# Two-layer latent and context mixer with attention, recurrences and output projections

A Trainium2 kernel in Tile, and a series of changes to it. Each change is traced through the code, then its result is given.

The kernel runs two mixer layers over 1024 latent and 256 context tokens, with attention and gated recurrences between dense projections. `split` turns an fp32 operand into a high and a low F32R part, on the scalar and vector engines, and TensorE adds three products per block into PSUM. Weights and activations come from DRAM through staging tiles into small rings of slots, where a tile waits until an earlier tile of its tag has been released. In the second layer `hg_out` also builds sums over heads in `s3`, `s5` and `s6`, `y_diff` writes differences to `sy`, `s3` and `s6`, and `wo_sums` builds weight sums, so that the last product is formed from seven half-size block products. Dependencies between tiles, slot waits and a few manual edges order the engines.

## The inputs

The reference program's inputs, by name, type and shape:

~~~text
x: float32 [1, 1024, 1024]
c: float32 [1, 1024]
ctx: float32 [1, 256, 1024]
c_ctx: float32 [1024]
norm_w: float32 [2, 1024]
w_ada: float32 [2, 1024, 3072]
b_ada: float32 [2, 3072]
w_in_ab: float32 [1, 1024, 9232]
b_gate_ab: float32 [1, 16]
q_norm_a: float32 [1, 64]
k_norm_a: float32 [1, 64]
rpb_a: float32 [1, 16, 15, 31]
h_norm_b: float32 [1, 1024]
w_out_ab: float32 [1, 2048, 1024]
w_in_c: float32 [1, 1024, 10240]
lb_c: float32 [2, 2048]
h_norm_c: float32 [1, 2048]
w_out_c: float32 [1, 2048, 1024]
~~~

## The kernel

This version passes the check below. Parts that the changes do not touch are left out, as marked.

~~~python
from contextlib import ExitStack, contextmanager
from itertools import islice
import numpy as np
import concourse.bass as bass
import concourse.tile as tile
from concourse import mybir
from concourse.masks import make_identity
F32 = mybir.dt.float32
F32R = mybir.dt.float32r
U8 = mybir.dt.uint8
AF = mybir.ActivationFunctionType
ALU = mybir.AluOpType
AX = mybir.AxisListType
PSUM = bass.MemoryType.PSUM
DRAM = bass.MemoryType.DRAM
P = 128
D = 1024
KD = D // P
LAT = 1024
CTX = 256
SQ = 256
T = LAT + CTX
NT = T // P
EPS = 1e-6
NEG = -1.0e30
MLB = 11
NA_R0 = (0, 4)
NA_R = (11, 12)
NA_C0 = (0, 8, 24, 40)
NA_W = (24, 32, 32, 24)
NA_TILES = [(rt, cb) for rt in range(2) for cb in range(4)]
NA_OFF = {}
# ... lines 33 to 36 left out
NA_TOT = _o
class Prog:
# ... lines 39 to 44 left out
    def t(self, pool, shape, dt=F32, tag=None, bufs=None):
        kw = {} if bufs is None else {"bufs": bufs}
        return pool.tile(list(shape), dt, tag=tag, name=self.nm(tag), **kw)
    def scratch(self, pool, name, shape):
        return self.a["dbg_" + name] if "dbg_" + name in self.a else self.t(pool, shape, F32, name)
    def ps(self, tag, shape, bufs=None):
        n = int(np.prod(shape[1:]))
        t = self.t(self.pp, [P, 512], F32, tag, bufs)
        v = t[: shape[0], :n]
        if len(shape) == 3:
            v = v.rearrange("p (a b) -> p a b", a=shape[1])
        return v
    def split(self, hi, lo, x):
        nc = self.nc
        m = nc.scalar.copy(hi, x)
        nc.vector.tensor_tensor(out=lo, in0=x, in1=hi.bitcast(F32), op=ALU.subtract)
        return m
    def wblock(self, pool, tag, srcs, nk, n, rawp=None, rawb=3, rawt="wraw", later=None, ring=None):
        nc = self.nc
        step = max(1, 512 // n)
        ns = nk // step
        if ring:
            whole = None
            los, his = [], []
        else:
            whole = [self.t(pool, [P, ns, 512], F32R, tag + c, 1) for c in "lh"]
            los, his = [[w[:, i, :] for i in range(ns)] for w in whole]
        w = _W(his, los, step, n)
        def piece(i):
            if ring:
                pl, tg, nb = ring[i] if isinstance(ring, (list, _Late)) else (pool, tag, ring)
                los.append(self.t(pl, [P, 512], F32R, tg + "l", nb))
                his.append(self.t(pl, [P, 512], F32R, tg + "h", nb))
            rw = rawp if isinstance(rawp, list) else (rawp or self.rawp, rawb, rawt)
            raw = self.t(rw[0], [P, 512], F32, rw[2], rw[1])
            r3 = raw.rearrange("p (k f) -> p k f", f=n)
            off = 0
            for s in srcs:
                c = s.shape[1]
                self.last_dma = nc.sync.dma_start(
                    out=r3[:, :, off : off + c],
                    in_=s[i * step * P : (i + 1) * step * P].rearrange("(k p) f -> p k f", p=P),
                )
                off += c
            self.split(his[i], los[i], raw)
        for i in range(ns):
            if later is None:
                piece(i)
            else:
                later.append(lambda i=i: piece(i))
        return w
    def wring(self, srcs, n):
        return self.wblock(self.wp, "w", srcs, KD, n, self.rawp, ring=self.slabs)
    def behind(self, m, first):
        self.tc.add_manual_dep(
            m.ins, first.ins.name,
            mybir.DependencyInfo(mybir.DependencyClass.NoSync, mybir.DependencyReason.DATA),
        )
    def dense(self, ps, lh, ll, rh, rl, nk, start=True, stop=True):
        mm = self.nc.tensor.matmul
        for k in range(nk):
            mm(ps, lhsT=lh(k), rhs=rh(k), start=(start and k == 0), stop=False)
            mm(ps, lhsT=lh(k), rhs=rl(k), start=False, stop=False)
            m = mm(ps, lhsT=ll(k), rhs=rh(k), start=False, stop=(stop and k == nk - 1))
        return m
# ... lines 110 to 123 left out
    def rsqrt(self, out, ssq, mul):
        g = self.nc.gpsimd
        g.tensor_scalar(out=out, in0=ssq, scalar1=mul, scalar2=EPS, op0=ALU.mult, op1=ALU.add)
        n = out.shape[1]
        g.tensor_tensor(out=out, in0=out, in1=self.mhalf[: out.shape[0], :n], op=ALU.pow)
# ... lines 129 to 147 left out
    def ada(self, l, pool, eng):
        nc, a = self.nc, self.a
        ab = self.ab[l]
        def done(ps):
            rows = self.t(pool, [P, 512], F32, "adarow", 1)
            nc.scalar.copy(rows, ps)
            p4 = self.ps("tr", [P, 4, 8])
            pick = self.ident.rearrange("p (j r) -> p j r", r=32)[:, :, 0:2]
            for m in range(4):
                nc.tensor.matmul(p4[:, m, :], lhsT=rows[:, m * P : (m + 1) * P], rhs=pick, start=True, stop=True)
            pss = self.t(pool, [P, 16, 2], F32, "adass", 1)
            nc.vector.tensor_copy(
                pss.rearrange("p (j m) v -> p m j v", m=4), p4.rearrange("p m (j v) -> p m j v", v=2)
            )
            bias = self.badap[:, l, :].rearrange("p (s k) -> p s k", s=2)
            for v in range(2):
                add = lambda i, s: nc.vector.tensor_tensor(
                    out=ab[:, i, v, :], in0=pss[:, 8 * s : 8 * s + 8, v], in1=bias[:, s, :], op=ALU.add
                )
                add(1, 0)
                add(0, 1)
                nc.vector.scalar_tensor_tensor(
                    out=ab[:, 0, v, :], in0=ab[:, 0, v, :], scalar=1.0, in1=self.normw[:, l, :],
                    op0=ALU.add, op1=ALU.mult,
                )
        return self.ada_rows([a["wada"][l][:, 0:2048]], pool, eng, done)
    def ada_gates(self, pool, eng):
        nc, a = self.nc, self.a
        bg = self.t(pool, [P, 512], F32, "bgrow", 1)
        nc.gpsimd.memset(bg, 0.0)
        at = [(l, b, 32 * (2 * l + b)) for l in range(2) for b in range(2)]
        for l, b, r in at:
            for v in range(2):
                nc.sync.dma_start(out=bg[r + v : r + v + 1, :], in_=a["bada_g"][l : l + 1, b * 512 : (b + 1) * 512])
        def done(ps):
            nc.vector.tensor_tensor(out=bg, in0=ps, in1=bg, op=ALU.add)
            for l, b, r in at:
                nc.sync.dma_start(out=self.gated[l, :, b * 512 : (b + 1) * 512], in_=bg[r : r + 2, :])
        return self.ada_rows([a["wada"][l][:, 2048:3072] for l in range(2)], pool, eng, done)
# ... lines 187 to 194 left out
    def mod_tr(self, l, xn, tt, pool, sink):
# ... lines 196 to 199 left out
        for j in range(0, KD, g):
# ... lines 201 to 206 left out
            for jj in range(g):
                A = self.ab[l][:, 0, v, j + jj : j + jj + 1]
                B = self.ab[l][:, 1, v, j + jj : j + jj + 1]
# ... lines 210 to 215 left out
    def open_h(self, es):
        self.hpool = es.enter_context(self.tc.tile_pool(name=self.nm("hp"), bufs=1, side="right"))
# ... lines 218 to 226 left out
    def na_values(self, b, pool=None, steps=iter(())):
        c0 = b * 256
        if pool:
            self.proj_wide(2 * D + c0, lambda s: self.vd[s, c0 : c0 + 512], pool, range(NT), steps=steps)
        else:
            self.proj_out(2 * D + c0, self.vd[:, c0 : c0 + 256])
    def proj_wide(self, c0, dst, pool, order, gate=None, steps=iter(())):
        nc = self.nc
        rings = [(self.wp, "w", self.slabs)] * 6 + [(pool, "wx", 2)] * 2
        w = self.wblock(None, "w", [self.a["wab"][:, c0 : c0 + 512]], KD, 512, self.rawp, ring=rings)
        for tt in order:
# ... lines 238 to 248 left out
            for step in islice(steps, 1):
                step()
    def proj_out_tr(self, c0, dst):
        nc = self.nc
        w = self.wring([self.a["wab"][:, c0 : c0 + 256]], 256)
        for j in range(2):
            for t0, n in ((LAT, CTX), (0, 512), (512, 512)):
# ... lines 256 to 259 left out
                nc.gpsimd.dma_start(out=dst[j, :, t0 : t0 + n], in_=v)
    def proj_out(self, c0, dst, gate=None, order=range(0, NT, 2), mark=False):
        nc = self.nc
        w = self.wring([self.a["wab"][:, c0 : c0 + 256]], 256)
# ... lines 264 to 281 left out
    def filler(self):
        p = self.tc.cur_priority
        self.tc.cur_priority = p + 1000000
        yield
        self.tc.cur_priority = p
    @contextmanager
    def urgent(self):
        p = self.tc.cur_priority
        self.tc.cur_priority = p - 1000000
        yield
        self.tc.cur_priority = p
    def ml_ahead(self, part, h, pool=None, mark=False):
        i = "qkvoz".index(part)
        c0 = (4 + i) * D + h * 256
        gate = {"o": self.gate_o, "z": self.gate_z}.get(part)
        if part in "qk":
            self.proj_out_tr(c0, self.mt[4 * i + h])
        elif pool:
            order = [8, 9] + (list(range(8)) if part == "v" else [4, 3, 5, 2, 6, 1, 7, 0])
            pair = self.md[4 * (i - 2) + h : 4 * (i - 2) + h + 2]
            self.proj_wide(c0, lambda s: pair[:, s, :].rearrange("h p f -> p h f"), pool, order, gate)
        else:
            self.proj_out(c0, self.md[4 * (i - 2) + h], gate, (8, 4, 2, 6, 0), mark)
    def ml_gates(self, pool, keep, steps):
# ... lines 306 to 336 left out
        G = self.t(pool, [36, T], F32, "gt", 1)
# ... lines 338 to 345 left out
        R = self.t(pool, [P, T], F32, "gR", 1)
        nc.vector.memset(R, 0.0)
        GG = self.t(pool, [36, T], F32, "gGG", 1)
# ... lines 349 to 392 left out
    def ml_load(self, h, pool):
        nc = self.nc
        st = {"k": {}, "q": {}, "v": {}, "S": {}}
        def load(t0, order):
            q = self.rope("q", h, t0, pool, "mqT", 6)
            kT = self.rope("k", h, t0, pool, "mkT", 2)
            for i in order:
                tt, s = t0 + i, slice(i * P, (i + 1) * P)
                v = self.t(pool, [P, 258], F32, "mv", MLB)
                nc.gpsimd.memset(v[:, 256:257], 1.0)
                nc.gpsimd.memset(v[:, 257:258], 0.0)
                nc.sync.dma_start(out=v[:, 0:256], in_=self.md[h, tt * P : (tt + 1) * P, :])
                st["v"][tt] = v
                st["q"][tt] = q[:, :, s]
                p = self.ps("tr", [P, 2, P])
                for j in range(2):
                    m = nc.tensor.transpose(p[:, j, :], kT[:, j, s], self.ident)
                    if h == 0 and t0 == 8:
                        self.behind(m, self.mark)
                st["k"][tt] = self.t(pool, [P, 256], F32, "mkn", MLB)
                nc.scalar.copy(st["k"][tt].rearrange("p (j f) -> p j f", j=2), p)
                ps = self.ps("s", [P, P])
                for j in range(2):
                    nc.tensor.matmul(ps, lhsT=kT[:, j, s], rhs=q[:, j, s], start=(j == 0), stop=(j == 1))
                st["S"][tt] = self.t(pool, [P, P], F32, "mST", MLB)
                nc.scalar.copy(st["S"][tt], ps)
        parts = [(8, (0, 1)), (2, (1, 0)), (4, (0, 1)), (6, (0, 1)), (0, (1, 0))]
        return st, [lambda p=p: load(*p) for p in parts]
# ... lines 421 to 438 left out
    def ml_rec(self, h, st, pool, nxt):
        nc = self.nc
        KS = 1.0 / 16.0
        seqs = [[8, 9] + list(range(8)), [9, 8] + list(range(7, -1, -1))]
        C = [None, None]
# ... lines 444 to 458 left out
        for i in range(NT):
            for d in range(2):
# ... lines 461 to 463 left out
                E = self.t(pool, [P, P], F32, "mE", 2)
# ... lines 465 to 467 left out
                SD = self.t(pool, [P, P], F32, "mSD", 2)
# ... lines 469 to 548 left out
    def na_qk(self, p2, pool):
# ... lines 550 to 554 left out
        for tt in range(0, NT, 2):
            ps = self.ps("mm", [P, 2, 256])
            for j in range(2):
                self.proj_nat(ps[:, j, :], w, tt + j, 0, 256)
            raw = self.t(self.wp, [P, 2, 256], F32, "ev", 2)
            nc.scalar.copy(raw, ps)
            n = self.t(pool, [P, 2, 2, P], F32, "aqn", 2)
            g = lambda t: t.rearrange("p a b -> p (a b)").rearrange("p (a b) -> p a b", b=64)
            n8 = n.rearrange("p a b c -> p (a b c)").rearrange("p (a b) -> p a b", b=64)
            nc.scalar.activation(n8, g(raw), AF.Square)
            r = self.t(pool, [P, 8], F32, "ar", 3)
            nc.vector.tensor_reduce(r, n8, axis=AX.X, op=ALU.add)
            self.rsqrt(r, r, 1.0 / 64)
            nc.vector.tensor_tensor(out=n8, in0=g(raw), in1=r.unsqueeze(2).to_broadcast([P, 8, 64]), op=ALU.mult)
            pt = self.ps("tq", [P, 4, P])
            for i in range(4):
                nc.tensor.transpose(pt[:, i, :], n[:, i % 2, i // 2, :], self.ident)
            pq = pt[:, 0:2, :].rearrange("p a b -> p (a b)")
            pk = pt[:, 2:4, :].rearrange("p a b -> p (a b)")
            s = slice(tt * P, (tt + 2) * P)
            for hd in range(2):
                own, oth = slice(hd * 64, (hd + 1) * 64), slice((1 - hd) * 64, (2 - hd) * 64)
                if tt < LAT // P:
                    qv = qs[hd][:, (tt // 4) * 512 : (tt // 4 + 1) * 512].rearrange("p (b r c) -> p r b c", b=4, r=8)
# ... lines 579 to 713 left out
    def wo_half(self, wsrc, rings, raw, later):
        return self.wblock(None, "wo", [wsrc[:, 0:512]], 16, 512, raw, later=later, ring=rings)
    def out_y(self, tt, q, ysrc, yp, bufs, raws=None, tag="y", ks=((0, 4), (4, 4)), late=None):
        pl, tg, nb = raws or (yp, "wraw", self.yraws)
        hi, lo = [], []
        for k, n in ks:
            yh = self.t(yp, [P, 512], F32R, tag + "h", bufs)
            yl = self.t(yp, [P, 512], F32R, tag + "l", bufs)
            k0 = q * 8 + k
            if callable(ysrc):
                yr = ysrc(k0, tt)
            else:
                yr = self.t(pl, [P, 512], F32, tg, nb)
                self.nc.sync.dma_start(
                    out=yr[:, 0 : n * P].rearrange("p (j t) -> p j t", j=n),
                    in_=ysrc[k0 : k0 + n, :, tt * P : (tt + 1) * P].rearrange("j p t -> p j t"),
                )
            m = self.split(yh[:, 0 : n * P], yl[:, 0 : n * P], yr[:, 0 : n * P])
            if late:
                self.behind(m, late)
            for j in range(n):
                hi.append(yh[:, j * P : (j + 1) * P])
                lo.append(yl[:, j * P : (j + 1) * P])
        return hi, lo
    def out_sum(self, ps, w, tt, qs, ysrc, yp, bufs, ys=None):
        mm = self.nc.tensor.matmul
        for q in qs:
            yh, yl = ys[q] if ys else self.out_y(tt, q, ysrc, yp, 2 * bufs)
            for k in range(8):
                kk = (q - qs[0]) * 8 + k
                mm(ps, lhsT=yh[k], rhs=w.h(kk), start=(kk == 0), stop=False)
                mm(ps, lhsT=yh[k], rhs=w.l(kk), start=False, stop=False)
                mm(ps, lhsT=yl[k], rhs=w.h(kk), start=False, stop=(kk == 8 * len(qs) - 1))
    def out_ahead(self, wsrc, nt, ysrc, yp, rings, raws, ys=None):
        acc = self.t(yp, [P, nt, 512], F32, "oacc", 1)
        rows = lambda q: [wsrc[q * D : (q + 1) * D, 512:D]]
# ... lines 750 to 755 left out
        return acc, self.wblock(None, "wo", rows(1), 8, 512, raws[1], ring=rings[1])
    def out_part(self, w, t0, q, ysrc, yp, sink, raws=None, ts=range(4), late=None):
        for t in ts:
            ps = self.ps("mm", [P, 512])
            self.out_sum(ps, w, t0 + t, (q,), ysrc, yp, 2, {q: self.out_y(t0 + t, q, ysrc, yp, 4, raws, late=late)})
            sink(t, ps)
    def out_tile(self, w, b, tt, ysrc, xsrc, xt, yp, op, bufs, ys=None, part=None):
        nc = self.nc
        ps = self.ps("mm", [P, 512])
# ... lines 765 to 779 left out
    def hg_proj(self, h, pool, w=None):
# ... lines 781 to 785 left out
        F = self.t(fp, [P, 2, LAT], F32, "gF", 1)
# ... lines 787 to 791 left out
        for d, t0, n in todo:
# ... lines 793 to 795 left out
            dst = Fc[:, d, :] if t0 == LAT else F[:, d, t0 : t0 + 512]
            nc.scalar.activation(dst, ps, AF.Sigmoid)
            nc.vector.tensor_scalar(out=dst, in0=dst, scalar1=olb, scalar2=lb, op0=ALU.mult, op1=ALU.add)
        q = {}
        w = self.wring([col(0)], P)
# ... lines 801 to 806 left out
            nc.vector.tensor_tensor(out=q[t0 // 512], in0=sg, in1=ps, op=ALU.mult)
        return dict(F=F, Fc=Fc, q=q)
    def hg_vz(self, h, st, pool):
        nc, a = self.nc, self.a
        col = lambda i: a["wc"][:, i * 2048 + h * P : i * 2048 + (h + 1) * P]
        w = self.wblock(pool, "wz", [col(3), col(4)], KD, 256)
        v = self.t(pool, [P, NT, P], F32, "gv", 2)
        z = self.t(pool, [P, NT - 2, P], F32, "gz", 1)
        ps = self.ps("mm", [P, CTX])
        self.proj_tr(ps, w, 0, LAT, CTX)
        vT = self.t(pool, [P, CTX], F32, "gEc", 1)
        nc.scalar.copy(vT, ps)
        pt = self.ps("tr", [P, 2, P])
        for j in range(2):
            nc.tensor.transpose(pt[:, j, :], vT[:, j * P : (j + 1) * P], self.ident)
        nc.scalar.copy(v[:, 8:10, :], pt)
        for tt in range(0, 8, 2):
            ps = self.ps("mm", [P, 2, 256])
            for j in range(2):
                self.proj_nat(ps[:, j, :], w, tt + j, 0, 256)
            nc.scalar.copy(v[:, tt : tt + 2, :], ps[:, :, 0:P])
            sg = self.t(pool, [P, 2, P], F32, "gsg", 1)
            nc.scalar.activation(sg, ps[:, :, P:256], AF.Sigmoid)
            nc.vector.tensor_tensor(out=z[:, tt : tt + 2, :], in0=sg, in1=ps[:, :, P:256], op=ALU.mult)
        st["v"], st["z"] = v, z
    def hg_ctx(self, st, pool):
        nc = self.nc
        Fc, v = st["Fc"], st["v"]
        E = self.t(pool, [P, 2, CTX], F32, "gEc", 1)
# ... lines 836 to 849 left out
        S = []
        for d in range(2):
            u = self.ps("s", [P, P])
            for j in range(2):
                nc.tensor.matmul(u, lhsT=kn[:, 2 * d + j, :], rhs=v[:, 8 + j, :], start=(j == 0), stop=(j == 1))
            s = self.t(pool, [P, P], F32, f"gS{d}", 10 if d else 2)
            nc.vector.tensor_copy(s, u)
            S.append(s)
        return S
    def hg_intra(self, st, pool):
        nc = self.nc
        F, q = st["F"], st["q"]
        K = self.t(pool, [P, 2, LAT], F32, "gK", 1)
        nc.vector.tensor_scalar(out=K, in0=F, scalar1=-1.0, scalar2=1.0, op0=ALU.mult, op1=ALU.add)
        Q = self.t(pool, [P, 2, LAT], F32, "gQ", 1)
        ks = [self.t(pool, [P, 512], F32, "gkn", 4) for _ in range(2)]
        for hf in (1, 0):
            s = slice(hf * 512, (hf + 1) * 512)
            nc.vector.tensor_tensor(out=ks[hf], in0=K[:, 0, s], in1=K[:, 1, s], op=ALU.add)
            for d in range(2):
                nc.vector.tensor_tensor(out=Q[:, 1 - d, s], in0=q[hf], in1=F[:, d, s], op=ALU.mult)
        hv = dict(Q=Q, K=K, T=F, D=self.t(pool, [P, 8, 64], F32, "gD", 1))
        hv["A"] = self.t(pool, [P, 8, P], F32, "gA", 1)
        pa = self.ps("s", [P, 8, 64])
        with self.urgent():
            for c in range(8):
                for b in range(2):
                    o = c % 4 * P + b * 64
                    self.strip(pa[:, c, :], b, ks[c // 4][:, o : o + 64], q[c // 4][:, o : o + 64])
        nc.vector.tensor_tensor(
            out=hv["D"], in0=pa, in1=self.lmask[:, 0, :].unsqueeze(1).to_broadcast([P, 8, 64]), op=ALU.mult
        )
        for lev in range(7):
            self.hg_level(hv, lev, pool)
        return hv
    def strip(self, out, b, lhsT, rhs):
        s = slice(b * 64, (b + 1) * 64)
        self.nc.tensor.matmul(out[s], lhsT=lhsT, rhs=rhs, start=True, stop=True, tile_position=(0, b * 64))
    def hg_close(self, H, pool):
        nc = self.nc
        H["kn"] = []
        for hf in (1, 0):
            kn = []
            for d in range(2):
                p = self.ps("tr", [P, 4, P])
                for c in range(4):
                    o = (hf * 4 + c) * P
                    nc.tensor.transpose(p[:, c, :], H["K"][:, d, o : o + P], self.ident)
                k_ = self.t(pool, [P, 512], F32, "gkn", 4).rearrange("p (a b) -> p a b", a=4)
                nc.scalar.copy(k_, p)
                kn.append(k_)
            H["kn"].insert(0, kn)
    def hg_level(self, H, lev, pool):
        nc = self.nc
        n, h = LAT, 1 << lev
        nb = n // (2 * h)
        K, Q, A, D, Tt = H["K"], H["Q"], H["A"], H["D"], H["T"]
        pick = lambda t: _skew(t[:, 0, :].rearrange("p (b s i) -> p b s i", s=2, i=h), 2, n)
        out = self.ps("s", [P, 8, 64])
        with self.urgent():
            if lev < 6:
                ksel = self.t(pool, [P, n], F32, "gksel", 1)
                m = nc.scalar.copy(ksel.rearrange("p (b s i) -> p b s i", s=2, i=h), pick(K))
                if lev == 5:
                    self.level = m
            for c in range(8):
                for b in range(2):
                    o = c * P + b * 64
                    r = out[:, c, :]
                    if lev < 6:
                        r = r.rearrange("p (b s i) -> p b s i", s=2, i=h)
                        lhsT, rhs = ksel[:, o : o + 64], pick(Q)[:, o // (2 * h) : (o + 64) // (2 * h)]
# ... lines 922 to 925 left out
            for t, o, step in ((Q, n + 1, -n - 1), (K, 1, n - 1)):
                v = bass.AP(t.tensor, t.offset, [list(t.ap[0]), [n + h, 2], [2 * h, nb], [1, h]])
                tot = bass.AP(Tt.tensor, Tt.offset + o, [list(Tt.ap[0]), [step, 2], [2, nb], [0, h]])
                nc.vector.tensor_tensor(out=v, in0=v, in1=tot, op=ALU.mult)
            Tv = Tt[:, :, 0 : 2 * nb].rearrange("p d (b s) -> p d b s", s=2)
            if lev == 6:
                H["T"] = self.t(pool, [P, 2, nb], F32, "gT", 1)
            nc.vector.tensor_tensor(out=H["T"][:, :, 0:nb], in0=Tv[:, :, :, 0], in1=Tv[:, :, :, 1], op=ALU.mult)
# ... lines 934 to 940 left out
    def hg_scan(self, st, H, S, pool):
# ... lines 942 to 953 left out
        for c in range(8):
# ... lines 955 to 957 left out
            o = o4[:, c % 4, :]
            nc.tensor.matmul(o, lhsT=H["A"][:, c, :], rhs=v[:, c, :], start=True, stop=False)
            nc.tensor.matmul(o, lhsT=H["Q"][:, 0, cs], rhs=sb[c], start=False, stop=False)
            nc.tensor.matmul(o, lhsT=H["Q"][:, 1, cs], rhs=Sf, start=False, stop=True)
            if c < 7:
                u = self.ps("s", [P, P])
                nc.tensor.matmul(u, lhsT=H["kn"][c // 4][0][:, c % 4, :], rhs=v[:, c, :], start=True, stop=True)
                s = self.t(pool, [P, P], F32, "gS0", 2)
                nc.vector.scalar_tensor_tensor(
                    out=s, in0=Sf, scalar=H["T"][:, 0, c : c + 1], in1=u, op0=ALU.mult, op1=ALU.add
                )
                Sf = s
            if c % 4 < 3:
                continue
            ss = self.t(pool, [P, 4], F32, "gss", 2)
            jk = self.t(pool, [P, P], F32, "gjk", 1)
            for i in range(4):
                nc.scalar.activation(jk, o4[:, i, :], AF.Square, accum_out=ss[:, i : i + 1])
            self.rsqrt(ss, ss, 1.0 / P)
            y4 = H["A"][:, c - 3 : c + 1, :]
            nc.vector.tensor_tensor(out=y4, in0=o4, in1=z[:, c - 3 : c + 1, :], op=ALU.mult)
            nc.gpsimd.tensor_tensor(out=y4, in0=y4, in1=ss.unsqueeze(2).to_broadcast([P, 4, P]), op=ALU.mult)
    def quarters(self, pool):
        two = [self.t(pool, [P, 2 * SQ], F32, t, 1) for t in ("gknc", "gEc")]
        return [t[:, i * SQ : (i + 1) * SQ] for t in two for i in range(2)]
    def wo_sums(self, i, j, pool):
        nc, w = self.nc, self.a["woc"]
        q = self.quarters(pool)
        r = slice(i * P, (i + 1) * P)
        for n in range(4):
            r0, c0 = (n // 2) * D + i * P, (n % 2) * 512 + j * SQ
            nc.gpsimd.dma_start(out=q[n], in_=w[r0 : r0 + P, c0 : c0 + SQ])
        sub = lambda o, x, y: nc.gpsimd.tensor_tensor(out=q[o], in0=q[x], in1=q[y], op=ALU.subtract)
        sub(0, 1, 0)
        sub(1, 3, 1)
        sub(3, 3, 0)
        sub(2, 2, 3)
        for n, o in enumerate((0, 1, 3, 2)):
            nc.gpsimd.dma_start(out=self.sw[n][r, j * SQ : (j + 1) * SQ], in_=q[o])
    def y_diff(self, h, pool):
        nc, y = self.nc, self.yd2
        x, z = [self.t(pool, [P, 512], F32, t, 1) for t in ("gknc", "gEc")]
        nc.gpsimd.dma_start(out=x, in_=y[h, :, 0:512])
        nc.gpsimd.dma_start(out=z, in_=y[h, :, 512:1024])
        nc.gpsimd.tensor_tensor(out=x, in0=z, in1=x, op=ALU.subtract)
        for dst in (self.sy, self.s3, self.s6):
            nc.gpsimd.dma_start(out=dst[h], in_=x)
    def hg_out(self, h, yn, pool, y, near=None):
        nc = self.nc
        for c in range(0, 8, 4):
            pt = self.ps("tr", [P, 4, P])
            for i in range(4):
                nc.tensor.transpose(pt[:, i, :], yn[:, c + i, :], self.ident)
            yt = self.t(*((near[2], [P, 512], F32, "lasty", 1) if near else (pool, [P, 512], F32, "gyt", 1)))
            sign = 1 if h >= 8 and c == 0 else 0
            nc.scalar.activation(yt, pt.rearrange("p a b -> p (a b)"), AF.Copy, scale=self.hnc[:, sign, h : h + 1])
            nc.gpsimd.dma_start(out=y[h, :, c * P : (c + 4) * P], in_=yt)
            if h < 8 and c:
                nc.gpsimd.dma_start(out=self.s5[h], in_=yt)
            if h >= 8:
                for dst in (self.s5, self.s6, self.s3) if c else (self.s3,):
                    nc.gpsimd.dma_start(out=dst[h - 8], in_=yt, accum_op=ALU.add)
            if near and c == 0:
                self.split(near[0], near[1], yt)
    def build(self):
        tc, nc, a = self.tc, self.nc, self.a
        dma = nc.sync.dma_start
        with ExitStack() as es:
            cp = es.enter_context(tc.tile_pool(name="const", bufs=1))
            dr = es.enter_context(tc.tile_pool(name="dram", bufs=1, space=DRAM))
            self.pp = _Banks(tc, es)
            self.gated = self.scratch(dr, "gated", [2, 2, D])
            self.vd = self.scratch(dr, "vd", [T, D])
            self.yd = self.scratch(dr, "yd", [16, P, T])
            self.yd2 = self.scratch(dr, "yd2", [16, P, LAT])
            self.Gd = self.scratch(dr, "Gd", [2, 4, T])
            self.mpd = self.scratch(dr, "mpd", [2, 4, NT])
            self.x1 = self.scratch(dr, "x1", [CTX, D])
            x1 = lambda tt: a["out"][tt * P : (tt + 1) * P] if tt < 8 else self.x1[(tt - 8) * P : (tt - 7) * P]
            self.md = self.scratch(dr, "md", [12, T, 256])
            self.mt = self.scratch(dr, "mt", [8, 2, P, T])
            self.sy, self.s3, self.s5, self.s6 = [self.scratch(dr, n, [8, P, 512]) for n in ("sy", "s3", "s5", "s6")]
            self.sw = [self.scratch(dr, f"sw{i}", [D, 512]) for i in range(4)]
            self.ident = self.t(cp, [P, P], F32, "ident")
            make_identity(nc, self.ident)
            self.mhalf = self.t(cp, [P, 8], F32, "mhalf")
            nc.vector.memset(self.mhalf, -0.5)
            self.ab = [self.t(cp, [P, 2, 2, KD], F32, f"ab{l}") for l in range(2)]
            def load(name, shape, eng=nc.gpsimd):
                t = self.t(cp, shape, F32, name)
                eng.dma_start(out=t, in_=a[name])
                return t
            self.sc = load("cT", [P, KD, 2], nc.sync)
            self.normw = load("normw", [P, 2, KD])
            self.badap = load("badap", [P, 2, 16])
            self.hnb = load("hnb", [P, KD])
            self.hnc = self.t(cp, [P, 2, 16], F32, "hnc")
            nc.gpsimd.dma_start(out=self.hnc[:, 0, :], in_=a["hnc"])
            nc.vector.tensor_scalar(
                out=self.hnc[:, 1, :], in0=self.hnc[:, 0, :], scalar1=-1.0, scalar2=None, op0=ALU.mult
            )
            qkn = self.t(cp, [P, 3], F32, "qkn")
            nc.gpsimd.dma_start(out=qkn[:, 0:2], in_=a["qkn"])
            self.qkn = qkn[:, 2:3]
# ... lines 1062 to 1082 left out
            edge = es.enter_context(tc.tile_pool(name="edge", bufs=1, side="right"))
# ... lines 1084 to 1088 left out
            mlk = l0.enter_context(tc.tile_pool(name="mlk", bufs=1))
            self.wp = l0.enter_context(tc.tile_pool(name="w0", bufs=2))
            self.rawp = self.wp
            self.slabs = 6
            with self.pp.phase(ad=1), tc.tile_pool(name="pre", bufs=2) as pool:
# ... lines 1094 to 1098 left out
                for tt in range(NT):
                    xts[tt] = self.t(pool, [P, D], F32, "x0", 6)
                    with tc.issue_after(self.last_dma.ins):
                        dma(out=xts[tt], in_=self.xin(tt))
                    self.norm(xts[tt], xts[tt], pool)
                for tt in range(0, NT, 2):
                    self.mod_tr(0, [xts[tt], xts[tt + 1]], tt, pool, self.h_sink(tt * P))
                self.na_values(0)
            with self.pp.phase(ad=1), tc.tile_pool(name="gates", bufs=1) as pool:
                self.rope_tab(pool, mlk)
                self.adab = 4
                self.wide_c(pool)
                steps = iter(self.ada(1, pool, nc.gpsimd) + self.ada_gates(pool, nc.gpsimd))
                self.ml_gates(pool, mlk, steps)
                self.na_values(1, pool, steps)
                with self.filler():
                    self.ml_ahead("q", 0)
            with tc.tile_pool(name="na", bufs=2) as pool, self.pp.phase(tq=1, s=2, acc=1):
                qk = self.na_qk(0, pool)
                z = self.na_z(0, pool)
                ahead = [("k", 0), ("q", 1), ("k", 1), ("q", 2), ("k", 2), ("q", 3)]
                for p2 in range(8):
# ... lines 1121 to 1133 left out
            with tc.tile_pool(name="ml", bufs=2) as pool, self.pp.phase(s=2, acc=2):
# ... lines 1135 to 1141 left out
                self.mask = self.t(pool, [P, 2, P], F32, "mmask", 1)
                dma(out=self.mask, in_=a["mmask"])
                st, parts = self.ml_load(0, pool)
                for ld in parts:
                    ld()
                for h in range(4):
                    nxt, parts = self.ml_load(h + 1, pool) if h < 3 else (None, None)
                    self.ml_rec(h, st, pool, parts)
                    st = nxt
                ys = [self.out_y(0, 0, self.yd, pool, 2, (self.wp, "ev", 2), "wx")]
                right.close()
                wr = es.enter_context(ExitStack())
                self.yraws = 3
                yp = wr.enter_context(tc.tile_pool(name="oy", bufs=1, side="right"))
                wo = (yp, "wo", 8)
                acc, w2 = self.out_ahead(
                    a["woab"], NT, self.yd, yp, ([(self.wp, "w", 6)] * 6 + [wo] * 2, [wo] * 8),
                    [[self.wp, 3, "wraw"]] * 2, ys,
                )
            l0.close()
            l1 = es.enter_context(ExitStack())
            lk = self.fp = l1.enter_context(tc.tile_pool(name="hgk", bufs=1))
            with tc.tile_pool(name="op0", bufs=2) as op, ExitStack() as wl:
                self.gate_bc(0, op, 2, 1)
                later = []
                wl1 = wl.enter_context(tc.tile_pool(name="wo1", bufs=1))
# ... lines 1168 to 1192 left out
                self.wp = right.enter_context(tc.tile_pool(name="w1", bufs=2, side="right"))
# ... lines 1194 to 1202 left out
                for tt in [8, 9, 4, 5, 6, 7, 0, 1, 2, 3]:
                    xt = self.t(op, [P, D], F32, "ox", 2)
                    self.out_tile(w1, 0, tt, self.yd, self.xin(tt), xt[:, 0:512], op, op, 2, ys)
                    ys = None
                    dma(out=xt[:, 512:D], in_=x1(tt)[:, 512:D])
                    if tt < 8:
                        nc.gpsimd.dma_start(out=x1(tt)[:, 0:512], in_=xt[:, 0:512])
# ... lines 1210 to 1213 left out
            with l1:
                pool = l1.enter_context(tc.tile_pool(name="hg", bufs=2))
                self.rawp = pool
                banks = l1.enter_context(ExitStack())
                banks.enter_context(self.pp.phase(s=3, acc=1))
                last = None
                st = self.hg_proj(0, pool, wf)
                for h in range(16):
                    hv = self.hg_intra(st, pool)
                    self.hg_vz(h, st, pool)
                    self.hg_close(hv, pool)
                    S = self.hg_ctx(st, pool)
                    self.hg_scan(st, hv, S, pool)
                    if h < 15:
                        st = self.hg_proj(h + 1, pool)
                    if h == 15:
                        rh.close()
                        yp = es.enter_context(tc.tile_pool(name="oy", bufs=1, side="right"))
                        last = [self.t(yp, [P, 512], F32R, t, 1) for t in ("lasth", "lastl")] + [yp]
                    self.hg_out(h, hv["A"], pool, self.yd2, last)
                    for i in [h] if h < 12 else [2 * h - 12, 2 * h - 11] if h < 14 else []:
                        self.wo_sums(i // 2, i % 2, pool)
                    if 0 < h < 9:
                        self.y_diff(h - 1, pool)
                self.yraws = 2
                wo, wr, raw = [(yp, "wo", 8)], [(self.wp, "w", 4)], [yp, 3, "woraw"]
                assert self.slabs == 4
                S, W, y2 = self.sy, a["woc"], self.yd2
                acc = [self.t(yp, [P, 4, 512], F32, f"oacc{i}", 1) for i in range(2)]
                block = lambda src, ring, later=None, raw=raw: self.wblock(
                    None, "wo", [src], 8, 512, raw, later=later, ring=ring
                )
                p, u = acc
                def add(out, x, y, op=ALU.add):
                    nc.vector.tensor_tensor(out=out, in0=x, in1=y, op=op)
                near = self.t(self.fp, [P, 4, 512], F32R, "gF", 1)
                ys = ([], [])
                for i, k in enumerate((0, 4)):
                    raw8 = self.t(pool, [P, 512], F32, "wraw", 3)
                    dma(
                        out=raw8.rearrange("p (j t) -> p j t", j=4),
                        in_=y2[k : k + 4, :, 0:P].rearrange("j p t -> p j t"),
                    )
                    self.split(near[:, 2 * i, :], near[:, 2 * i + 1, :], raw8)
                    for part, n in zip(ys, (2 * i, 2 * i + 1)):
                        part += [near[:, n, j * P : (j + 1) * P] for j in range(4)]
                w = block(W[0:D, 0:512], wr * 4 + wo * 4, None, [pool, 3, "wraw"])
                ps = self.ps("mm", [P, 512])
                self.out_sum(ps, w, 0, (0,), None, yp, 2, {0: ys})
                nc.scalar.copy(p[:, 0, :], ps)
                self.out_part(w, 0, 0, y2, yp, lambda t, ps: nc.scalar.copy(p[:, t, :], ps), None, range(1, 4), late=self.level)
                w = block(self.sw[1], wo * 4 + wr * 4)
                self.out_part(w, 0, 0, S, yp, lambda t, ps: add(u[:, t, :], p[:, t, :], ps, ALU.subtract))
                w2 = block(W[D : 2 * D, 0:512], wo * 8)
                m2 = []
                for t in range(4):
                    if t == 2:
                        banks.close()
                        es.enter_context(self.pp.phase(c=4))
                    m2.append(self.ps("c" if t > 1 else "mm", [P, 512]))
                    hi, lo = self.out_y(t, 1, y2, yp, 4, ks=((0, 4), (4, 3)))
                    self.dense(m2[t], lambda i: hi[i], lambda i: lo[i], w2.h, w2.l, 7, True, False)
                def m5_part(t, k, raws):
                    hi, lo = self.out_y(t, 0, self.s5, yp, 4, raws, ks=((k, 4),))
                    self.dense(
                        m5[t], lambda i: hi[i], lambda i: lo[i], lambda i: w5.h(k + i), lambda i: w5.l(k + i),
                        4, k == 0, k == 4,
                    )
                later, r16 = [], []
                w5 = block(self.sw[0], _Late(wr * 4, r16), later)
                for ld in later[:4]:
                    ld()
                del later[:4]
                w5_dma = self.last_dma
                m5 = [self.ps("c", [P, 512]) for _ in range(2)]
                for t in range(2):
                    m5_part(t, 0, None)
                for t in range(4):
                    at = slice(t * P, (t + 1) * P)
                    self.dense(
                        m2[t], lambda i: last[0][:, at], lambda i: last[1][:, at], lambda i: w2.h(7), lambda i: w2.l(7),
                        1, False, True,
                    )
            with tc.tile_pool(name="op1", bufs=2) as op, ExitStack() as wl, tc.issue_after(w5_dma.ins):
                wl1 = wl.enter_context(tc.tile_pool(name="wo1", bufs=1))
                r16 += [(wl1, "wo", 12)] * 8
                w6 = block(self.sw[2], r16, later)
                w3 = block(W[D : 2 * D, 512:D], r16, later)
                w4 = block(self.sw[3], r16, later)
                gates = []
                for b in range(2):
# ... lines 1305 to 1307 left out
                def final(tt, b, x, y, op_=ALU.add):
# ... lines 1309 to 1312 left out
                    nc.gpsimd.dma_start(out=a["out"][r, c], in_=g, accum_op=ALU.add)
                def loads():
                    for ld in later[:2]:
                        ld()
                    del later[:2]
# ... lines 1318 to 1322 left out
                def f5(t, ps):
                    nc.scalar.copy(e[:, t, :], ps)
                    add(p[:, t, :], ps, p[:, t, :])
                    loads()
                def f6(t, ps):
                    add(u[:, t, :], ps, u[:, t, :])
                    add(p[:, t, :], ps, p[:, t, :])
                    final(4 + t, 1, u[:, t, :], e[:, t, :])
                    loads()
                def f3(t, ps):
                    final(t, 1, p[:, t, :], ps, ALU.subtract)
                    loads()
                loads()
                for t in range(4):
                    f2(t, m2[t])
                m5 += [self.ps("mm", [P, 512]) for _ in range(2)]
                for t in range(2, 4):
                    m5_part(t, 0, raws)
                for t in range(4):
                    m5_part(t, 4, raws)
                    f5(t, m5[t])
                self.out_part(w6, 0, 0, self.s6, yp, f6, raws)
                self.out_part(w3, 0, 0, self.s3, yp, f3, raws)
                self.out_part(w4, 4, 1, y2, yp, lambda t, ps: final(4 + t, 0, ps, u[:, t, :]), raws)
    def xin(self, tt):
        a = self.a
        return a["x"][tt * P : (tt + 1) * P] if tt < 8 else a["ctx"][(tt - 8) * P : (tt - 7) * P]
class _Late:
# ... lines 1351 to 1354 left out
class _W:
    def __init__(self, hi, lo, step, n):
        self.hi, self.lo, self.step, self.n = hi, lo, step, n
    def part(self, t, k):
        return t[k // self.step][:, k % self.step * self.n : (k % self.step + 1) * self.n]
    def h(self, k):
        return self.part(self.hi, k)
    def l(self, k):
        return self.part(self.lo, k)
class _Banks:
    def __init__(self, tc, es):
        self.tc = tc
        self.outer = es.enter_context(tc.tile_pool(name="psum", bufs=2, space=PSUM))
# ... lines 1368 to 1370 left out
    def phase(self, **tags):
        with self.tc.tile_pool(name="ps" + "".join(tags), bufs=1, space=PSUM) as pool:
            self.inner = {t: (pool, n) for t, n in tags.items()}
            yield
        self.inner = {}
    def tile(self, shape, dt, tag, name, bufs=None):
        pool, n = self.inner[tag] if tag in self.inner else (self.outer, self.n[tag])
        return pool.tile(shape, dt, tag=tag, name=name, bufs=n)
# ... lines 1379 to 1382 left out
_INS = [
# ... lines 1384 to 1413 left out
def layout(inp):
# ... lines 1415 to 1442 left out
    o["sel"] = np.tile(np.eye(2, dtype=np.float32), (2, 1))
    return o
def kernel(**inputs):
# ... lines 1446 to 1450 left out
    for name in _INS:
        v = np.ascontiguousarray(arr[name])
        aps[name] = nc.dram_tensor(f"in_{name}_dram", v.shape, mybir.dt.from_np(v.dtype), kind="ExternalInput").ap()
        arrays[f"in_{name}_dram"] = v
    aps["out"] = nc.dram_tensor("out_0_dram", [LAT, D], F32, kind="ExternalOutput").ap()
# ... lines 1456 to 1460 left out
~~~

## The check

Each version is built for the chip and then run in the instruction-level simulator with its race detector on. The run must end, and the outputs must be finite and agree with the reference within bounds. A version can fail by a data race (a PSUM bank conflict among them), a semaphore race, a deadlock, NaN or inf, wrong values, a read of memory that it has not written, or a refusal by the build. The simulator fills memory that was never written with NaN and refuses most reads of bytes that still belong to an earlier tile. Tile gives a tile its slot at its first write; tiles of one tag take their slots in the order in which the code first writes them, while other ready work may be reordered; a deadlock over slots is found when the kernel is built.

## Change 1, to the kernel above

~~~diff
--- before.py
+++ after.py
@@ -1015,10 +1015,11 @@
             if h < 8 and c:
                 nc.gpsimd.dma_start(out=self.s5[h], in_=yt)
             if h >= 8:
-                for dst in (self.s5, self.s6, self.s3) if c else (self.s3,):
+                for dst in (self.s6, self.s3) if near and c else (self.s5, self.s6, self.s3) if c else (self.s3,):
                     nc.gpsimd.dma_start(out=dst[h - 8], in_=yt, accum_op=ALU.add)
             if near and c == 0:
                 self.split(near[0], near[1], yt)
+        return yt
     def build(self):
         tc, nc, a = self.tc, self.nc, self.a
         dma = nc.sync.dma_start
~~~

With `near` set and `c` nonzero, `hg_out` no longer accumulates `yt` into `self.s5`, and it now returns the last `yt`. Two things are to be checked: whether `self.s5[7]` holds every term that `m5_part` needs when `out_y` reads it, and whether `self.s6` and `self.s3` still receive every accumulation that their readers need.

In `hg_out` the index `dst[h - 8]` is 7 for head 15, the only head for which `near` is set. `self.s5[7]` is first written at `h == 7`, `c == 4`, by `nc.gpsimd.dma_start(out=self.s5[h], in_=yt)`. Its other term is the accumulation of head 15 at `c == 4`. For `near and c` the tuple is now `(self.s6, self.s3)`, and the caller drops the returned `yt`. `s5[7]` therefore holds head 7 alone.

For `s6` and `s3`, that tuple still names both at `c == 4`. At `c == 0` the test `near and c` is 0, and the last branch still gives `(self.s3,)`. Heads 8 to 14 have `near` equal to `None` and at `c == 4` use all three targets. These two sums stay complete.

`m5_part(t, 4, raws)` reads `s5[4:8]` and multiplies its last slice by `w5.h(7)` and `w5.l(7)`. Every `m5[t]` lacks head 15 there. `f5` copies it to `e` and adds it to `p`, and both reach `final` with block 1. The output is finite and wrong.

Verdict: it gives wrong values.

Result: the version gave wrong values.

~~~text
output 0 (1, 1024, 1024): relative error 1.482e-01 (under 2e-2 is asked for); farthest at (0, 761, 736): 2.1331069469451904 for -1.53275465965271
~~~

## Change 2, to the kernel above

~~~diff
--- before.py
+++ after.py
@@ -1047,6 +1047,7 @@
                 t = self.t(cp, shape, F32, name)
                 eng.dma_start(out=t, in_=a[name])
                 return t
+            self.t(cp, [P, 16], F32, "pad")
             self.sc = load("cT", [P, KD, 2], nc.sync)
             self.normw = load("normw", [P, 2, KD])
             self.badap = load("badap", [P, 2, 16])
@@ -1148,7 +1149,7 @@
                     nxt, parts = self.ml_load(h + 1, pool) if h < 3 else (None, None)
                     self.ml_rec(h, st, pool, parts)
                     st = nxt
-                ys = [self.out_y(0, 0, self.yd, pool, 2, (self.wp, "ev", 2), "wx")]
+                ys = [self.out_y(0, 0, self.yd, pool, 2, (self.wp, "wraw", 3), "wx")]
                 right.close()
                 wr = es.enter_context(ExitStack())
                 self.yraws = 3
~~~

The change requests a `pad` tile in `cp` that no code writes, and moves the raw tile of the first `out_y` call from tag `ev` to `wraw` in `self.wp`. Two things are to be checked: whether the build accepts a `pad` tile that is never written, and whether that raw tile can take a `wraw` slot in first-write order without a circular wait with `out_ahead`.

The call `self.t(cp, [P, 16], F32, "pad")` binds its result to no name, so no instruction can write or read it. A slot is given at a first write, and this tile has none: it takes no slot and makes no other tile wait. The NaN fill matters only to a reader. The request is 64 bytes per partition, where the Trainium skill's SBUF page counts about 208 KiB usable.

`out_y` has two groups in `ks`, so it asks for two raw tiles of `[P, 512]`, the shape that `wblock` already uses for `wraw`. Each DMA fills 4 × 128 = 512 columns, and the only readers are the two instructions of `split`. Those write `wxh` and `wxl`, two slots each for two tiles.

In first-write order the two raw tiles stand before the pieces that `out_ahead` stages through `[self.wp, 3, "wraw"]`. A later piece waits for a `split` that needs nothing from `out_ahead`. The long-lived `ys` are the split parts, which hold no `wraw` slot, so every wait points backwards.

Verdict: it passes the check.

Result: the version passed the check.

## Change 3, to the kernel above

~~~diff
--- before.py
+++ after.py
@@ -562,7 +562,7 @@
             g = lambda t: t.rearrange("p a b -> p (a b)").rearrange("p (a b) -> p a b", b=64)
             n8 = n.rearrange("p a b c -> p (a b c)").rearrange("p (a b) -> p a b", b=64)
             nc.scalar.activation(n8, g(raw), AF.Square)
-            r = self.t(pool, [P, 8], F32, "ar", 3)
+            r = self.t(pool, [P, 8], F32, "ar", 4)
             nc.vector.tensor_reduce(r, n8, axis=AX.X, op=ALU.add)
             self.rsqrt(r, r, 1.0 / 64)
             nc.vector.tensor_tensor(out=n8, in0=g(raw), in1=r.unsqueeze(2).to_broadcast([P, 8, 64]), op=ALU.mult)
@@ -810,6 +810,7 @@
         nc, a = self.nc, self.a
         col = lambda i: a["wc"][:, i * 2048 + h * P : i * 2048 + (h + 1) * P]
         w = self.wblock(pool, "wz", [col(3), col(4)], KD, 256)
+        st["ss"] = [self.t(pool, [P, 4], F32, "gss", 2) for _ in range(2)]
         v = self.t(pool, [P, NT, P], F32, "gv", 2)
         z = self.t(pool, [P, NT - 2, P], F32, "gz", 1)
         ps = self.ps("mm", [P, CTX])
@@ -856,7 +857,7 @@
             nc.vector.tensor_copy(s, u)
             S.append(s)
         return S
-    def hg_intra(self, st, pool):
+    def hg_intra(self, h, st, pool):
         nc = self.nc
         F, q = st["F"], st["q"]
         K = self.t(pool, [P, 2, LAT], F32, "gK", 1)
@@ -870,6 +871,8 @@
                 nc.vector.tensor_tensor(out=Q[:, 1 - d, s], in0=q[hf], in1=F[:, d, s], op=ALU.mult)
         hv = dict(Q=Q, K=K, T=F, D=self.t(pool, [P, 8, 64], F32, "gD", 1))
         hv["A"] = self.t(pool, [P, 8, P], F32, "gA", 1)
+        if h == 0:
+            self.t(pool, [P, 16], F32, "pad", 1)
         pa = self.ps("s", [P, 8, 64])
         with self.urgent():
             for c in range(8):
@@ -969,7 +972,7 @@
                 Sf = s
             if c % 4 < 3:
                 continue
-            ss = self.t(pool, [P, 4], F32, "gss", 2)
+            ss = st["ss"][c // 4]
             jk = self.t(pool, [P, P], F32, "gjk", 1)
             for i in range(4):
                 nc.scalar.activation(jk, o4[:, i, :], AF.Square, accum_out=ss[:, i : i + 1])
@@ -1219,7 +1222,7 @@
                 last = None
                 st = self.hg_proj(0, pool, wf)
                 for h in range(16):
-                    hv = self.hg_intra(st, pool)
+                    hv = self.hg_intra(h, st, pool)
                     self.hg_vz(h, st, pool)
                     self.hg_close(hv, pool)
                     S = self.hg_ctx(st, pool)
~~~

The change gives `ar` four buffers, requests both `gss` tiles of a head in `hg_vz` instead of `hg_scan`, and adds an unwritten `pad` tile at `h == 0`. Two things are to be checked: whether each `gss` tile takes its slot only after the earlier head's use of it has ended, and whether the build accepts a `pad` tile that is never written.

`hg_vz` puts two `gss` tiles into `st["ss"]`, and the same dictionary reaches `hg_scan`. The guard `if c % 4 < 3` lets only `c` = 3 and `c` = 7 through, so `c // 4` picks tile 0 and then tile 1. Four `Square` activations fill columns 0 to 3 through `accum_out`, `rsqrt` works in place, and the gpsimd multiply into `y4` is the last reader.

A slot is given at the first of those activations, not at the request, so the order over 16 heads is the old one: 32 tiles through two slots, each from the third on waiting for the tile two before it. For tile 0 of head `h + 1` that is tile 0 of head `h`, whose multiply needs nothing later. `st = self.hg_proj(h + 1, pool)` makes a new dictionary, so no head reuses an old tile.

The `pad` tile is requested once, bound to no name, and has no writer and no reader. It takes no slot and holds up nothing. The fourth `ar` buffer only moves a wait to an older trip, and the caller passes the new `h`.

Verdict: it passes the check.

Result: the version passed the check.
